# A change to a kernel

A Trainium2 kernel in Tile. Each change is traced through the code before it is run; then its result is given, and at the end why.

## The inputs

From the reference program:

~~~python
D_MODEL = 1024
BATCH = 1
SEQ = 256
DEPTH = 2
N_A_LAYERS = max(1, DEPTH // 2)
N_B_LAYERS = DEPTH - N_A_LAYERS
D_RNN = 1536
N_RNN_BLOCKS = 16
RNN_BLOCK = D_RNN // N_RNN_BLOCKS
CONV_WIDTH = 4
RGLRU_C = 8.0
D_FF = -(-8 * D_MODEL // (3 * 256)) * 256
N_HEADS = 16
N_KV_GROUPS = 4
HEADS_PER_GROUP = N_HEADS // N_KV_GROUPS
D_QK = 96
D_V = 64
ROPE_DIMS = D_QK // 4
ROPE_THETA = 500000.0
CMP_BLOCK = 32
CMP_STRIDE = 16
CMP_HIDDEN = 256
SEL_BLOCK = 64
SEL_TOPK = 8
WINDOW = 512
Q_BLOCK = 128
N_BRANCH = 3
EPS = 1e-6
DEPTH_2 = 1
CHUNK = 64
N_PREV_CHUNKS = 8
BAND = (N_PREV_CHUNKS + 1) * CHUNK
HEAD_DIM = 64
H_A = 8
H_B = 4
V_DIM_B = 2 * HEAD_DIM
W_A = H_A * HEAD_DIM
QK_B = H_B * 2 * HEAD_DIM
W_B = H_B * V_DIM_B
REL_CLIP = 128
N_REL = 2 * REL_CLIP + 1
ROT_DIM = HEAD_DIM // 4
D_FF_2 = 4 * D_MODEL
LN_EPS = 1e-5
RMS_EPS = 1e-5
NEG_INF = -1e30
DEEPNORM_ALPHA = (2.0 * DEPTH_2) ** 0.25
DEEPNORM_BETA = (8.0 * DEPTH_2) ** -0.25
N_GATES = 2
def setup_inputs(seed=0):
    out = dict(first_inputs(seed))
    for name, value in second_inputs(seed + 1).items():
        if name != "x":
            out[name + "_2"] = value
    return out
def setup_inputs(seed=0):
    import zlib
    import numpy as np
    out = dict(_drawn_inputs(seed))
    spreads = {}
    factors = {'norm_g': 3.971,
     'a_conv_b': 3.758,
     'a_b_ra': 8.0,
     'a_b_ix': 8.0,
     'kv_norm_g': 8.0,
     'cmp_pos_k': 8.0,
     'cmp_pos_v': 12.178,
     'b_gate_bias': 52.41,
     'b_gate_2': 6.33,
     'rel_bias_2': 2.995,
     'lambda_q1_2': 8.0,
     'lambda_k1_2': 8.0,
     'lambda_q2_2': 46.568,
     'lambda_k2_2': 36.936,
     'subln_g_2': 5.672,
     'ln1_b_2': 2.708,
     'ln2_b_2': 2.798}
    for name, (base, spread) in spreads.items():
        noise = np.random.default_rng([zlib.crc32(name.encode()), seed]).standard_normal(out[name].shape)
        drawn = base * np.exp(spread * noise) if base else spread * noise
        out[name] = __import__('jax').numpy.asarray(drawn.astype(out[name].dtype))
    for name, factor in factors.items():
        out[name] = (out[name] * factor).astype(out[name].dtype)
    return out
~~~

## The kernel

This version passes the check below. Parts that the changes do not touch are left out, as marked.

~~~python
from contextlib import ExitStack
import numpy as np
import concourse.bass as bass
import concourse.tile as tile
from concourse import mybir
F32 = mybir.dt.float32
F32R = mybir.dt.float32r
I32 = mybir.dt.int32
AF = mybir.ActivationFunctionType
ALU = mybir.AluOpType
AX = mybir.AxisListType
PSUM = bass.MemoryType.PSUM
P = 128
T = 256
DM = 1024
KD = 8
DR = 1536
NR = 12
DFF = 2816
NF = 22
DFF2 = 4096
NF2 = 32
NFK = 4
LAG2 = 7
NH = 16
NG = 4
NC = 15
NEG = -1.0e30
EPS1 = 1e-6
EPS2 = 1e-5
ALPHA = 2.0 ** 0.25
PW = 1024
POOL_HI = {18, 20, 22, 24, 26, 28}
POOL_LO = {5, 132}
QK_SCALE = 96.0 ** -0.5
HM = 72
WARM = 12
FSQ = (3,)
QP0 = ()
QP = {0: (1, 0), 1: (1, 1), 2: (1, 2), 4: (2, 0), 5: (2, 1), 6: (2, 2), 8: (3, 0), 9: (3, 1), 10: (3, 2)}
LAGD = 4
GW = 0
BB = 3
FS = (1, 1)
CV = {}
_cv_n = 0
def _cv(name, n):
    global _cv_n
    CV[name] = _cv_n
    _cv_n += n
for _n, _w in (
    ("g00", 8), ("g01", 8), ("g10", 8), ("g11", 8), ("gkv", 8), ("gfin", 8),
    ("l1g", 8), ("l1b", 8), ("l2g", 8), ("l2b", 8),
    ("cw", 48), ("cb", 12), ("bra", 12), ("bix", 12), ("lam", 12),
    ("bg1", 1), ("bg2", 16), ("sub", 1),
    ("tiny", 1), ("hpi", 1), ("invf", 1), ("bmask", 4), ("sgn2", 1),
):
    _cv(_n, _w)
CB = {}
_cb_n = 0
for _n, _w in (("ident", 128), ("tri", 128), ("cos", 256), ("sin", 256), ("cmk", 32), ("cm01", 32)):
    CB[_n] = _cb_n
    _cb_n += _w
def _perm96(h):
    rest = h * 96 + np.arange(32, 96)
    rope = h * 96 + np.arange(0, 32)
    return rest, rope
def _proj_cols(base, h0):
    rope = np.concatenate([base + _perm96(h)[1] for h in range(h0, h0 + 4)])
    r0 = np.concatenate([base + _perm96(h)[0] for h in (h0, h0 + 1)])
    r1 = np.concatenate([base + _perm96(h)[0] for h in (h0 + 2, h0 + 3)])
    return rope, r0, r1
def stream_order():
    o = []
    km = lambda n: o.extend([(n, i) for i in range(4)])
    km("win_k")
    o.extend([("win", j) for j in (4, 5, 6, 7, 8, 9, 12, 13)])
    o.extend([("gra", 0), ("gix", 0), ("win", 10), ("win", 11), ("gra", 1), ("gix", 1), ("win", 14), ("win", 15),
              ("gra", 2), ("gix", 2), ("win", 16), ("win", 17), ("gra", 3), ("gix", 3), ("win", 18), ("win", 19),
              ("win", 20), ("win", 21), ("wout", 0), ("wout", 1), ("win", 22), ("win", 23)])
    o.extend([("wout", k) for k in range(2, 12)])
    def ffn(l):
        km(f"gu{l}_k")
        for f in range(2, NF):
            o.extend([(f"gu{l}", f), (f"gu{l}", NF + f)])
            if f >= LAGD:
                o.append((f"dn{l}", f - LAGD))
        o.extend([(f"dn{l}", f) for f in range(NF - LAGD, NF)])
    ffn(0)
    km("kv_k")
    o.append(("kv", "vc1"))
    km("v1")
    o.extend([("kv", n) for n in ("ks_rope", "ks_r0", "ks_r1", "kw_rope", "kw_r0", "kw_r1")])
    o.extend([("w1k", i) for i in range(8)])
    o.extend([("w1v", i) for i in range(4)])
    for g in range(4):
        o.extend([("q", g, n) for n in range(3)])
    o.extend([("wo", k) for k in range(8)])
    ffn(1)
    km("qb_k")
    o.extend([("in2", j) for j in range(16, 20)])
    km("vb")
    o.extend([("in2", j) for j in range(0, 8)])
    km("va")
    o.extend([("in2", 24 + j) for j in range(10)])
    o.extend([("wab", 0), ("wab", 1)])
    for m in range(2, 8):
        o.extend([("wo2", m - 2), ("in2", 32 + m), ("wab", m)])
    o.extend([("wo2", 6), ("wo2", 7)])
    km("f1_k")
    o.extend([("f1", f) for f in range(4, LAG2)])
    for f in range(LAG2, NF2):
        o.append(("f2", f - LAG2))
        o.append(("f1", f))
    o.extend([("f2", f) for f in range(NF2 - LAG2, NF2)])
    return o
def pack_stream(d):
    order = stream_order()
    n = len(order) + (len(order) & 1)
    out = np.zeros((n // 2, P, 2, PW), np.float32)
    w_in = d["a_w_in"][0]
    kv = d["kv_w"]
    kc = _proj_cols(0, 0)
    ks = _proj_cols(640, 0)
    kw = _proj_cols(1280, 0)
    kvc = {
        "kc_rope": kc[0], "kc_r0": kc[1], "kc_r1": kc[2],
        "vc0": 384 + np.arange(128), "vc1": 512 + np.arange(128),
        "ks_rope": ks[0], "ks_r0": ks[1], "ks_r1": ks[2],
        "kw_rope": kw[0], "kw_r0": kw[1], "kw_r1": kw[2],
    }
    wv1 = np.concatenate([kv[:, 1024:1280], kv[:, 1664:1920]], 1)
    wq = d["b_w_q"][0]
    in2 = d["w_in_2"][0]
    pk = np.concatenate([np.arange(32, 96), np.arange(0, 32)])
    w1k = d["cmp_w1_k"].reshape(32, 96, 256)[:, pk, :]
    w1v = d["cmp_w1_v"].reshape(16, 128, 256)
    ar = lambda j: np.arange(j * 128, j * 128 + 128)
    def mo(w, cols):
        k = w.shape[0] // 128
        return w[:, cols].reshape(k, 128, 128).transpose(1, 0, 2).reshape(128, k * 128)
    def kmaj(w, cl, i):
        x = np.concatenate([w[i * 256:(i + 1) * 256, c] for c in cl], 1)
        return x.reshape(2, 128, 512).transpose(1, 0, 2).reshape(128, 1024)
    def band(wb, g):
        dn = np.zeros((384, 384), np.float32)
        for i in range(4):
            dn[96 * i:96 * i + 96, 96 * i:96 * i + 96] = wb[4 * g + i]
        return np.concatenate([dn[128 * a:128 * a + 128, 128 * b:128 * b + 128] for b, a in BANDS], 1)
# ... lines 150 to 200 left out
BANDS = ((0, 0), (0, 1), (1, 0), (1, 1), (1, 2), (2, 1), (2, 2))
def pack_small(d):
    cv = np.zeros((P, _cv_n), np.float32)
    def put(name, a):
        a = np.asarray(a, np.float32)
        if a.ndim == 1:
            a = a.reshape(-1, 128).T if a.size >= 128 else a[:, None]
        cv[:a.shape[0], CV[name]:CV[name] + a.shape[1]] = a
# ... lines 209 to 267 left out
    lamv = np.broadcast_to(
        np.concatenate([d["lambda_q1_2"][0], d["lambda_k1_2"][0], d["lambda_q2_2"][0], d["lambda_k2_2"][0]]), (P, 256))
    pos = np.broadcast_to(d["positions_2"].reshape(1, T), (P, T))
    c = np.ascontiguousarray
    l2rows = np.broadcast_to(np.concatenate([d["ln2_g_2"][0], d["ln2_b_2"][0]]), (P, 2 * DM))
    return dict(l2rows=c(l2rows), cv=cv, cb=cb, posk=posk, posv=c(posv), w2k=w2k.reshape(P, 256), w2v=c(w2v).reshape(P, 128),
                wg=c(wg).reshape(P, 384), bias=c(bias).reshape(P, 2048), lamv=c(lamv), pos=c(pos).astype(d["positions_2"].dtype))
class _Gen:
    __slots__ = ("g", "done")
    def __init__(self, g):
        self.g = g
        self.done = False
    def step(self):
        if not self.done:
            try:
                next(self.g)
            except StopIteration:
                self.done = True
class _Locks:
    def __init__(self):
        self.n = {}
    def hold(self, name, cap=1, n=1):
        while self.n.get(name, 0) + n > cap:
            yield
        self.n[name] = self.n.get(name, 0) + n
    def drop(self, name, n=1):
        self.n[name] -= n
class Build:
    locks = _Locks
    RAWB = 4
    SPB = 6
    LA = 4
    LAD = 3
    def __init__(self, ctx, tc, aps, dbg=None):
# ... lines 302 to 311 left out
        self.pool_lo = POOL_LO
        self.pos = 0
        self.gens = []
        mk = lambda name, bufs=1, **k: ctx.enter_context(tc.tile_pool(name=name, bufs=bufs, **k))
# ... lines 316 to 319 left out
    def dump(self, name, src, rows=None):
        k = "dbg_" + name
        if k in self.ap:
            self.nc.sync.dma_start(self.ap[k], src)
    def spawn(self, g, first=False):
        h = _Gen(g)
        self.gens.insert(0 if first else len(self.gens), h)
        return h
    def tick(self):
        for h in list(self.gens):
            h.step()
        self.gens = [h for h in self.gens if not h.done]
    def ensure(self, h):
        n = 0
        while not h.done:
            self.tick()
            n += 1
            assert n < 1000, "stuck"
    def _dma_to(self, c):
        n = (len(self.order) + 1) // 2
        while self.dma_i <= min(c, n - 1):
            i = self.dma_i
            t = self.wp.tile([P, 2, PW], F32, tag="raw", name=f"raw{i}", bufs=self.RAWB)
# ... lines 343 to 350 left out
    def _dims(self, key):
        if key[0] == "w1k":
            return 96, PW
        if key[0] in ("gra", "gix"):
            return P, 896
        return P, PW
    def _hi_to(self, i):
        while self.hi_i <= min(i, len(self.order) - 1):
# ... lines 359 to 362 left out
            hi = self.wp.tile([P, PW], F32R, tag="whi", name=f"whi{j}", bufs=self.SPB)
# ... lines 364 to 369 left out
    def _lo_to(self, i):
        while self.lo_i <= min(i, len(self.order) - 1):
            j = self.lo_i
            self._hi_to(j)
            r, n = self._dims(self.order[j])
            src = self.raw[j // 2][:r, j & 1, :n]
            hi = self.sp[j]
            lo = self.wp.tile([P, PW], F32R, tag="wlo", name=f"wlo{j}", bufs=self.SPB)
            eng = self.nc.gpsimd if j in self.pool_lo else self.nc.vector
            eng.tensor_tensor(lo[:r, :n], src, hi[:r, :n].bitcast(F32), ALU.subtract)
            self.sp[j] = (hi, lo)
            self.lo_i += 1
    def take(self, key):
        i = self.pos
        assert self.order[i] == key, (self.order[i], key)
        self.pos += 1
        self._dma_to((i + self.LA) // 2 + self.LAD)
        self._hi_to(i + self.LA)
        self._lo_to(i + self.LA - 1)
        return self.sp.pop(i)
    def bank(self, i, cols=512, name="ps"):
        return self.psp.tile([P, cols], F32, tag=f"b{i}", name=f"{name}_b{i}", bufs=1)
    def mm(self, out, lhsT, rhs, start, stop):
        self.nc.tensor.matmul(out, lhsT, rhs, start=start, stop=stop, skip_group_check=True)
    def mm3(self, out, w, a, start, stop):
        (wh, wl), (ah, al) = w, a
        self.mm(out, wh, ah, start, False)
        self.mm(out, wh, al, False, False)
        self.mm(out, wl, ah, False, stop)
    def blk(self, w, b):
        s = slice(b * 128, (b + 1) * 128)
        return w[0][:, s], w[1][:, s]
    def m_outer(self, key, out, act, kn=8, w=None, b0=0):
        if w is None:
            w = self.take(key)
        for k in range(kn):
            self.mm3(out, self.blk(w, b0 + k), act(k), k == 0, k == kn - 1)
            if k % 4 == 3:
                self.tick()
    def k_first(self, name, outs, act):
        for i in range(4):
            w = self.take((name, i))
            for kk in range(2):
                k = 2 * i + kk
                for m in range(4):
                    out, first = outs[m]
                    self.mm3(out, self.blk(w, kk * 4 + m), act(k), first and k == 0, k == 7)
                self.tick()
    def k_outer(self, key, accs, act, first, last):
        w = self.take(key)
        for m in range(8):
            out, st = accs[m]
            self.mm3(out, self.blk(w, m), act, first and st, last)
            if m % 4 == 3:
                self.tick()
    def accs_pairs(self, banks):
        ts = [self.bank(b, name="acc") for b in banks]
        out = []
        for m in range(8):
            out.append((ts[m // 2][:, (m & 1) * T:(m & 1) * T + T], m & 1 == 0))
        return ts, out
    def col(self, name, j=0, n=1, rows=slice(0, P)):
        c = CV[name] + j
        return self.cv[rows, c:c + n]
    def load_consts(self):
        nc, ap = self.nc, self.ap
        cp = self.cp
        self.ones = cp.tile([P, P], F32, name="ones")
        nc.gpsimd.memset(self.ones, 1.0)
        self.hT = self.hp.tile([P, KD, T], F32, name="hT")
        self.cv = cp.tile([P, _cv_n], F32, name="cv")
        self.ident = cp.tile([P, 128], F32, name="ident")
        nc.scalar.dma_start(self.hT[:, 0:1], ap["x"][:, 0:1])
        nc.scalar.dma_start(self.cv, ap["cv"])
        warm = cp.tile([P, 1], F32, name="warm")
        nc.scalar.activation(warm, self.ones[:, 0:1], AF.Tanh)
        t = self.wp.tile([P, 2, PW], F32, tag="raw", name="raw0", bufs=self.RAWB)
# ... lines 447 to 460 left out
    def load_consts2(self, pool):
        nc, ap, cp = self.nc, self.ap, self.cp
        self.cb = self.early.tile([P, _cb_n], F32, name="cb")
# ... lines 464 to 466 left out
        self.mb = cp.tile([P, T], F32, name="mb")
        nc.gpsimd.memset(self.mb, 0.0)
        nc.gpsimd.memset(self.mb[0:64, 192:256], NEG)
        self.mq = cp.tile([P, 384], F32, name="mq")
# ... lines 471 to 474 left out
        self.lamv = pool.tile([P, 256], F32, name="lamv")
        nc.scalar.dma_start(self.lamv, ap["lamv"])
        self.posi = pool.tile([P, T], I32, name="posi")
        nc.scalar.dma_start(self.posi, ap["pos"])
    def newton(self, pool, v, n, name, eng=None):
        nc = self.nc
        E = eng or nc.vector
        t = pool.tile([P, n], F32, tag=f"nw_t{n}", name=name + "_t", bufs=2)
        y = pool.tile([P, n], F32, tag=f"nw_y{n}", name=name + "_y", bufs=2)
# ... lines 484 to 495 left out
    def newton1(self, pool, v, name):
        V = self.nc.vector
        c = pool.tile([P, 4], F32, name=name + "_n")
# ... lines 499 to 508 left out
    def colsum(self, ps, c0, s):
        for tt in range(2):
            self.mm(ps[:, c0 + tt:c0 + tt + 1], s[:, tt * 128:(tt + 1) * 128], self.ones[:, 0:1], True, True)
    def diag(self, colt, name):
        out = []
        for tt in range(2):
            dg = self.sm.tile([P, P], F32, tag="diag", name=f"{name}{tt}", bufs=4)
            self.nc.vector.tensor_scalar(dg, self.ident, colt[:, tt:tt + 1], None, ALU.mult)
            out.append(dg)
        return out
    def bcast(self, ps, c0, dgs):
        for tt in range(2):
            self.mm(ps[:, c0 + tt * 128:c0 + tt * 128 + 128], self.ones, dgs[tt], True, True)
    def fold(self, s2, name):
        s = self.sm.tile([P, T], F32, tag="fold", name=name, bufs=2)
        self.nc.gpsimd.tensor_tensor(s, s2[:, 0], s2[:, 1], ALU.add)
        return s
    def rms_stats(self, s, bank, eps, res, name, wait=0):
# ... lines 527 to 531 left out
        v = self.sm.tile([P, 2], F32, tag="var", name=name + "v", bufs=2)
        nc.vector.tensor_scalar(v, ps[:, 0:2], 1.0 / DM, eps, ALU.mult, ALU.add)
        rc = self.newton(self.sm, v, 2, name)
        c = self.sm.tile([P, 2], F32, tag="rcol", name=name + "c", bufs=2)
# ... lines 536 to 542 left out
        r = self.sm.tile([P, T], F32, tag="rrow", name=name + "r", bufs=2)
        nc.scalar.activation(r, ps2[:, 0:T], AF.Copy)
        res["col"], res["row"] = c, r
    def split_act(self, hi, lo, src, g):
        nc = self.nc
        nc.scalar.activation(hi, src, AF.Copy, scale=g)
        nc.vector.scalar_tensor_tensor(lo, src, g, hi.bitcast(F32), ALU.mult, ALU.subtract)
    def act_pair(self, name):
        return [self.hp.tile([P, KD, 258], F32R, tag=t, name=name + t, bufs=1) for t in ("xh", "xl")]
    def residual(self, accs, gname, name, scale_in=None):
        nc = self.nc
        xh, xl = self.act_pair(name)
        tot = self.sm.tile([P, 2, T], F32, tag="sqs", name=name + "s", bufs=1)
        if accs is None:
            return self.first_split(gname, xh, xl, tot)
        def evac(b):
            if b < 4:
                hs = self.hT[:, 2 * b:2 * b + 2]
                nc.vector.tensor_tensor(hs, accs[b].rearrange("p (a t) -> p a t", a=2), hs, ALU.add)
        evac(0)
        for b in range(4):
# ... lines 564 to 569 left out
            else:
                sq = self.sm.tile([P, 2, T], F32, tag="sq", name=f"{name}q{b}", bufs=2)
# ... lines 572 to 576 left out
    def first_split(self, gname, xh, xl, tot):
        nc = self.nc
        for k in range(KD):
            j = k // 2
            if k & 1 == 0:
                hi, lo = (self.wp.tile([P, PW], F32R, tag=t, name=f"{t}{j}", bufs=self.SPB) for t in ("whi", "wlo"))
# ... lines 583 to 594 left out
            if k & 1:
                hs = self.hT[:, k - 1:k + 1]
                sq = tot if k == 1 else self.sm.tile([P, 2, T], F32, tag="sq", name=f"x0q{j}", bufs=2)
# ... lines 598 to 605 left out
    def recurrent(self, ctx):
        nc, tc = self.nc, self.tc
        pool = ctx.enter_context(tc.tile_pool(name="rg", bufs=1))
        V = nc.vector
        sp2, nsp4 = (pool.tile([P, NR], F32, name=n) for n in ("sp2", "nsp4"))
        hb = pool.tile([P, 2 * NR], F32, name="hb")
# ... lines 612 to 620 left out
        def conv_pair(ps, p):
# ... lines 622 to 624 left out
            for c in cs:
                xc[c] = pool.tile([P, T], F32, tag="xc", name=f"xc{c}", bufs=12)
            xb = pool.tile([P, 2, T + 3], F32, tag="xb", name=f"xb{p}", bufs=2)
# ... lines 628 to 638 left out
            h = pool.tile([P, 2, T], F32R, tag="xch", name=f"xch{p}", bufs=4)
# ... lines 640 to 642 left out
            l = pool.tile([P, 2, T], F32R, tag="xcl", name=f"xcl{p}", bufs=4)
# ... lines 644 to 647 left out
        def gate_chain(pss, g):
            c0 = 3 * g
            t2 = pool.tile([P, 3, T], F32, tag="t2", name=f"t2_{g}", bufs=4)
            aa = pool.tile([P, 3, T], F32, tag="aa", name=f"aa_{g}", bufs=3)
            for j in range(3):
                c = c0 + j
                ti = pool.tile([P, T], F32, tag="ti", name=f"ti{c}", bufs=2)
                tr = pool.tile([P, T], F32, tag="tr", name=f"tr{c}", bufs=2)
# ... lines 656 to 671 left out
        def scan(g):
            t2, aa = mid.pop(g)
            V.scalar_tensor_tensor(t2, aa, 1.0, t2, ALU.add, ALU.mult)
            yield
            for j in range(3):
                nc.gpsimd.tensor_tensor(xc[3 * g + j], xc[3 * g + j], t2[:, j], ALU.mult)
            yield
            yield
            for j in range(3):
                V.tensor_tensor_scan(t2[:, j], aa[:, j], xc.pop(3 * g + j), 0.0, ALU.mult, ALU.add)
                rec[3 * g + j] = t2[:, j]
                yield
        def y_pair(ps, p):
            while p > 2 and not yg[p - 3].done:
                yield
            y = pool.tile([P, 2, T], F32, tag="yy", name=f"y{p}", bufs=3)
# ... lines 688 to 691 left out
            t = pool.tile([P, 2, T], F32, tag="yt", name=f"yt{p}", bufs=2)
# ... lines 693 to 707 left out
            h = pool.tile([P, 2, T], F32R, tag="rgh", name=f"rgh{p}", bufs=3)
            l = pool.tile([P, 2, T], F32R, tag="rgl", name=f"rgl{p}", bufs=3)
# ... lines 710 to 715 left out
        def xpair(p, bank):
            ps = self.bank(bank)
            for a in range(2):
                self.m_outer(("win", 2 * p + a), ps[:, a * T:a * T + T], act)
            cg[p] = self.spawn(conv_pair(ps, p))
# ... lines 721 to 737 left out
        def ypair(p, bank):
            ps = self.bank(bank)
            for a in range(2):
                self.m_outer(("win", NR + 2 * p + a), ps[:, a * T:a * T + T], act)
            yg[p] = self.spawn(y_pair(ps, p), True)
# ... lines 743 to 755 left out
        def out_step(c):
            nonlocal ts, accs
            if ts is None:
                ts, accs = self.accs_pairs((6, 7, 0, 1))
            self.ensure(yg[c // 2])
            self.k_outer(("wout", c), accs, rgs.pop(c), c == 0, c == NR - 1)
# ... lines 762 to 768 left out
    def decay(self, pool, sp2, nsp4, hb):
        V = self.nc.vector
        lam = self.col("lam", 0, NR)
        tn = lambda nm, w=NR, dt=F32: pool.tile([P, w], dt, name=nm)
# ... lines 773 to 822 left out
    def ffn(self, l, accs_in, gname, ctx, mb, ab):
        nc, tc = self.nc, self.tc
        V = nc.vector
        pool = ctx.enter_context(tc.tile_pool(name=f"ff{l}", bufs=1))
# ... lines 827 to 833 left out
        def chain(ps, f):
            while not hst.done:
                yield
            fw = pool.tile([P, 2, T], F32, tag="fw", name=f"fw{f}", bufs=3)
# ... lines 838 to 840 left out
            t = pool.tile([P, T], F32, tag="ft", name=f"ft{f}", bufs=3)
# ... lines 842 to 846 left out
            h = pool.tile([P, T], F32R, tag="fh", name=f"fh{f}", bufs=5)
            o = pool.tile([P, T], F32R, tag="fl", name=f"fl{f}", bufs=5)
# ... lines 849 to 855 left out
        def down(f):
            nonlocal ts, accs
            if ts is None:
                ts, accs = self.accs_pairs(ab)
            self.ensure(hs[f])
            self.k_outer((f"dn{l}", f), accs, a_out.pop(f), f == 0, f == NF - 1)
# ... lines 862 to 871 left out
    def nsa(self, accs_in, ctx):
        nc, tc = self.nc, self.tc
        V = nc.vector
        main = ctx.enter_context(tc.tile_pool(name="nsa", bufs=1))
        inner = ExitStack()
        pool = inner.enter_context(tc.tile_pool(name="nsc", bufs=1))
# ... lines 878 to 883 left out
        k_ext = main.tile([P, NG, 528], F32, name="k_ext")
        nc.gpsimd.memset(k_ext, 0.0)
        pcs = [main.tile([P, 2, 4, 32], F32, name=f"pc{i}") for i in range(2)]
        for t in pcs:
            nc.gpsimd.memset(t, 0.0)
        posk = pool.tile([96, 32], F32, name="posk")
        posv = pool.tile([P, 32], F32, name="posv")
        w2k = pool.tile([P, 2, 128], F32, name="w2k")
        w2v = pool.tile([P, 2, 64], F32, name="w2v")
        wg = pool.tile([P, 8, 48], F32, name="wg")
# ... lines 894 to 897 left out
        hbg = pool.tile([48, 1], F32, name="hbg")
        V.tensor_scalar(hbg, self.col("bg1", rows=slice(0, 48)), 0.5, None, ALU.mult)
        kca = pool.tile([96, NG, T], F32, name="kca")
        vT = pool.tile([P, 2, T], F32, name="vT")
        row = lambda r=slice(0, P): st["row"][r]
        def rest_evac(ps, dst, rows_row):
            v = ps.rearrange("p (a t) -> p a t", a=2)
            for a in range(2):
                r = slice(64 * a, 64 * a + 64)
                V.tensor_tensor(dst(a), v[r], rows_row[r].unsqueeze(1).to_broadcast([64, 2, T]), ALU.mult)
        def kcmp_evac():
            while not hst.done:
                yield
            rest_evac(bk[1], lambda a: kca[0:64, a::2], row())
            yield
            for g in range(NG):
                r = slice(32 * g, 32 * g + 32)
                V.tensor_tensor(kca[64:96, g], bk[0][r, 0:T], row(r), ALU.mult)
            V.tensor_tensor(vT[:, 0], bk[0][:, T:], row(), ALU.mult)
# ... lines 917 to 919 left out
        def vc_evac():
            while not hst.done:
                yield
            V.tensor_tensor(vT[:, 1], b2[:, 0:T], row(), ALU.mult)
        hvc = self.spawn(vc_evac())
        def new_block(name):
            p = [pool.tile([P, 16, HM], F32R, tag=t, name=name + t, bufs=2) for t in ("bh", "bl")]
            for t in p:
                nc.gpsimd.memset(t[:, :, 60:HM].bitcast(F32), 0.0)
            return p
        bkk = [new_block("bk0"), new_block("bk1")]
        bvv = []
        def block_split(p, ls, src, rows):
            h, l = p
            nc.scalar.activation(h[rows, ls, 0:60], src, AF.Copy)
            yield
            V.tensor_tensor(l[rows, ls, 0:60], src, h[rows, ls, 0:60].bitcast(F32), ALU.subtract)
        def blocks_k():
            while not hkc.done:
                yield
            for h in range(2):
                for q in range(2):
                    ls = slice(16 * h + 8 * q, 16 * h + 8 * q + 8)
                    src = kca[:, :, 16 * h:16 * h + 240].rearrange("p g (n l) -> p l g n", l=16)[:, 8 * q:8 * q + 8]
                    t = pool.tile([P, 8, 60], F32, tag="blk", name=f"blk{h}{q}", bufs=2)
                    V.tensor_tensor(t[0:96].rearrange("p l (g n) -> p l g n", g=4), src,
                                    posk[:, ls].unsqueeze(2).unsqueeze(3).to_broadcast([96, 8, 4, NC]), ALU.add)
                    yield from block_split(bkk[h], slice(8 * q, 8 * q + 8), t[0:96], slice(0, 96))
        def blocks_v():
# ... lines 949 to 951 left out
            for h in range(2):
                t = pool.tile([P, 8, 60], F32, tag="blk", name=f"blkv{h}", bufs=2)
# ... lines 954 to 968 left out
        vv = main.tile([P, 2, 512], F32, name="vv")
        hvv = self.v_proj("v1", (3, 4), act, vv, st, hst)
        mask12 = [r + 12 if r < 12 else r - 12 if r < 24 else r for r in range(32)]
        def k_evac(psr, pr, c0):
            while not hst.done:
                yield
            u = main.tile([P, T], F32, tag="r_u", name=f"ku{c0}", bufs=2)
            V.tensor_tensor(u, psr[:, 0:T], row(), ALU.mult)
            sh = main.tile([P, T], F32, tag="r_s", name=f"ks{c0}", bufs=2)
# ... lines 978 to 996 left out
        def q_act():
            for k in range(KD):
                self.split_act(qh[:, k, 0:T], ql[:, k, 0:T], self.hT[:, k], self.col("g10", k))
                yield
# ... lines 1001 to 1004 left out
        for i in range(8):
# ... lines 1006 to 1015 left out
            if i == 3:
                bvv.extend(new_block("bv"))
            self.tick()
        self.ensure(hbv)
# ... lines 1020 to 1031 left out
        gTk = pool.tile([P, 2, 60], F32, name="gTk")
        gTv = pool.tile([P, 2, NG, 4, 32], F32, name="gTv")
        nc.gpsimd.memset(gTv, 0.0)
        vpad = main.tile([P, NG, 4, 64], F32, name="vpad")
        gcol = main.tile([P, 2, 48], F32, name="gcol")
        def hidden():
            y = pool.tile([60, 512], F32, tag="hy", name="hy", bufs=1)
            t = pool.tile([60, 512], F32, tag="ht", name="ht", bufs=1)
# ... lines 1040 to 1076 left out
        def gates():
# ... lines 1078 to 1082 left out
            t = pool.tile([48, T], F32, tag="gt", name="gt", bufs=1)
# ... lines 1084 to 1093 left out
        rqc = main.tile([P, 2], F32, name="rqc")
        nrq = main.tile([P, 2, 2], F32, name="nrq")
# ... lines 1096 to 1098 left out
        def q_rope(psr, g):
            qe = q_ext[g] = main.tile([P, 4, T], F32, tag="qe", name=f"qe{g}", bufs=2)
            u = main.tile([P, T], F32, tag="r_u", name=f"qu{g}", bufs=2)
# ... lines 1102 to 1105 left out
            sh = main.tile([P, T], F32, tag="r_s", name=f"qs{g}", bufs=2)
# ... lines 1107 to 1117 left out
        def q_rest(pr, g):
            while g not in q_ext:
                yield
            v = pr.rearrange("p (a t) -> p a t", a=2)
            for a in range(2):
                nc.scalar.activation(q_ext[g][0:64, a::2], v[64 * a:64 * a + 64], AF.Copy)
                yield
        hqe, hqr, qst = {}, {}, {}
        def q_piece(g, n):
            if n == 0:
                qst["r"] = self.bank(3, name="qr")
                self.m_outer(("q", g, 0), qst["r"][:, 0:T], actq)
                hqr[g] = self.spawn(q_rope(qst["r"], g))
            else:
                if n == 1:
                    qst["p"] = self.bank(7, name="qp")
                self.m_outer(("q", g, n), qst["p"][:, (n - 1) * T:n * T], actq)
                if n == 2:
                    hqe[g] = self.spawn(q_rest(qst["p"], g), True)
# ... lines 1137 to 1147 left out
        pool = ctx.enter_context(tc.tile_pool(name="nsb", bufs=1))
# ... lines 1149 to 1153 left out
        def sbank(name):
            b = sbk[0] % 3
            sbk[0] += 1
            return self.bank(b, name=name)
        def soft(yb, xb, h):
            g, j = h // 4, h % 4
            sm = pool.tile([P, 2, 384], F32, tag="sm", name=f"sm{h}", bufs=4)
            mx = pool.tile([P, 4], F32, tag="mx", name=f"mx{h}", bufs=3)
            if j == 0:
                scm[g] = pool.tile([P, 2, 4, NC], F32, tag="scm", name=f"scm{g}", bufs=2)
# ... lines 1164 to 1175 left out
            sums = pool.tile([P, 4], F32, tag="sums", name=f"sums{h}", bufs=3)
# ... lines 1177 to 1196 left out
        def cmp_soft(g):
            e = scm.pop(g)
            ev = e.rearrange("p a j n -> p (a j) n")
            m = pool.tile([P, 8], F32, tag="cmx", name=f"cmx{g}", bufs=2)
# ... lines 1201 to 1222 left out
            t = pool.tile([P, T], F32, tag="pct", name=f"pct{g}", bufs=2)
# ... lines 1224 to 1242 left out
        def transp(h):
            self.ensure(hsm[h])
            sm = pts.pop(h)
            pt = pool.tile([P, 2, 384], F32, tag="pt", name=f"pt{h}", bufs=5)
            for br in range(2):
                ps = self.bank(4 + br, name="pT")
                for i in range(3):
                    nc.tensor.transpose(ps[:, 128 * i:128 * i + 128], sm[:, br, 128 * i:128 * i + 128], self.ident)
                nc.scalar.activation(pt[:, br], ps[:, 0:384], AF.Copy)
            ptt[h] = pt
            turned.add(h)
# ... lines 1254 to 1270 left out
        def o_evac(p):
            oh = pool.tile([P, T], F32R, tag="oh", name=f"oh{p}", bufs=8)
            ol = pool.tile([P, T], F32R, tag="ol", name=f"ol{p}", bufs=8)
            ob = obank.pop(p)
            nc.scalar.activation(oh, ob[:, 0:T], AF.Copy)
            yield
            V.tensor_tensor(ol, ob[:, 0:T], oh.bitcast(F32), ALU.subtract)
            osp[p] = (oh, ol)
# ... lines 1279 to 1326 left out
        def ev():
            while not hst.done:
                yield
            for tt in range(2):
                nc.scalar.activation(dst[:, tt], pss[tt], AF.Copy, scale=st["col"][:, tt:tt + 1])
        return self.spawn(ev(), True)
    def rope2(self, pool):
        nc = self.nc
        G = nc.gpsimd
        tn = lambda n: pool.tile([P, T], F32, name=n)
        a, n, nl = tn("rp_a"), tn("rp_n"), tn("rp_l")
        def pause():
            for _ in range(3):
                yield
# ... lines 1341 to 1375 left out
    def lambda2(self, pool):
        nc = self.nc
        V = nc.vector
        t = pool.tile([P, 2, 64], F32, name="lm_t")
        lv = self.lamv.rearrange("p (a b d) -> p a b d", a=2, b=2)
        V.tensor_tensor(t, lv[:, :, 0], lv[:, :, 1], ALU.mult)
        e = pool.tile([P, 2], F32, name="lm_e")
        V.tensor_reduce(e, t, AX.X, ALU.add)
        nc.scalar.activation(e, e, AF.Exp)
        V.tensor_tensor(self.nlam, e[:, 1:2], e[:, 0:1], ALU.subtract)
        V.tensor_scalar(self.nlam, self.nlam, 0.2, None, ALU.subtract)
    def mixer2(self, accs_in, ctx, keep):
        nc, tc = self.nc, self.tc
        V = nc.vector
        pool = ctx.enter_context(tc.tile_pool(name="mx", bufs=1))
        inner = ExitStack()
        main, pool = pool, inner.enter_context(tc.tile_pool(name="mxa", bufs=1))
# ... lines 1393 to 1398 left out
        qa = pool.tile([P, 8, T], F32, name="qa")
        qb = pool.tile([P, 8, T], F32, name="qb")
# ... lines 1401 to 1403 left out
        ka = pool.tile([P, 4, T], F32, name="ka")
        kb = pool.tile([P, 4, T], F32, name="kb")
        va = pool.tile([P, 2, 512], F32, name="va")
        vb = pool.tile([P, 2, 512], F32, name="vb")
        sub = pool.tile([P, 1], F32, name="sub8")
        V.tensor_scalar(sub, self.col("sub"), 0.8, None, ALU.mult)
        hbg = main.tile([P, 16], F32, name="hbg2")
        V.tensor_scalar(hbg, self.col("bg2", 0, 16), 0.5, None, ALU.mult)
        r8 = pool.tile([P, T], F32, name="r8")
        def scale_row():
            while not hst.done:
                yield
            V.tensor_scalar(r8, st["row"], 0.125, None, ALU.mult)
# ... lines 1417 to 1420 left out
        def rope_pair(ps, rowt, p, is_q):
# ... lines 1422 to 1424 left out
            u = pool.tile([P, 2, T], F32, tag="u2", name=f"u2_{is_q}{p}", bufs=2)
            V.tensor_tensor(u, ps.rearrange("p (a t) -> p a t", a=2), b2(rowt), ALU.mult)
            sh = pool.tile([P, 2, T], F32, tag="sh2", name=f"sh2_{is_q}{p}", bufs=2)
# ... lines 1428 to 1439 left out
        def qa_pair(ps, p):
            while not hr8.done:
                yield
            for a in range(2):
                r = slice(64 * a, 64 * a + 64)
                V.tensor_tensor(qa[r, 4 * p + a:4 * p + 4:2], ps[r].rearrange("p (a t) -> p a t", a=2), b2(r8, r), ALU.mult)
        def ka_pair(ps, p):
            while not hr8.done:
                yield
            V.tensor_tensor(ka[:, 2 * p:2 * p + 2], ps.rearrange("p (a t) -> p a t", a=2), b2(st["row"]), ALU.mult)
        hp = [self.spawn(rope_pair(bk[p], r8, p, 1)) for p in range(2)]
        def pair(j, bank, fn):
            ps = self.bank(bank, name="pj")
            for a in range(2):
                self.m_outer(("in2", j + a), ps[:, a * T:a * T + T], act)
            hp.append(self.spawn(fn(ps), True))
        krow = lambda ps, p: rope_pair(ps, st["row"], p, 0)
        def kgen(p):
            def f(ps):
                def g():
                    while not hr8.done:
                        yield
                    yield from rope_pair(ps, st["row"], p, 0)
                return g()
            return f
# ... lines 1465 to 1467 left out
        def resid2():
            while not hst.done:
                yield
            for k in range(KD):
                V.scalar_tensor_tensor(self.hT[:, k], self.hT[:, k], self.col("gfin", k), st["row"], ALU.mult, ALU.mult)
                yield
                yield
# ... lines 1475 to 1477 left out
        th = main.tile([P, 10, T], F32, name="th")
        oa, ob = {}, {}
        sbk = [0]
        def sbank():
            b = sbk[0] % 3
            sbk[0] += 1
            return self.bank(b, name="s2")
        def scores(q, k, name):
            ps = sbank()
            self.mm(ps[:, 0:128], q[:, 0:128], k[:, 0:128], True, True)
            self.mm(ps[:, 128:384], q[:, 128:256], k, True, True)
            return ps
        def soft(ps, mask, name):
            sm = pool.tile([P, 384], F32, tag="sm2", name="sm" + name, bufs=5)
            mx = pool.tile([P, 2], F32, tag="mx2", name="mx" + name, bufs=4)
            sums = pool.tile([P, 2], F32, tag="su2", name="su" + name, bufs=4)
            V.tensor_tensor_reduce(sm[:, 128:384], ps[:, 128:384], mask, 1.0, -3.0e38, ALU.add, ALU.max, mx[:, 1:2])
            V.tensor_tensor_reduce(sm[:, 0:128], ps[:, 0:128], mask[:, 128:256], 1.0, -3.0e38, ALU.add, ALU.max, mx[:, 0:1])
            V.tensor_scalar(mx, mx, -1.0, None, ALU.mult)
            return sm, mx, sums
        def soft_exp(sm, mx, sums):
            for i, c in ((0, slice(0, 128)), (1, slice(128, 384))):
                nc.scalar.activation(sm[:, c], sm[:, c], AF.Exp, bias=mx[:, i:i + 1], accum_out=sums[:, i:i + 1])
        def transposed(sm, name):
            ps = self.bank(3, name="pT2")
            for i in range(3):
                self.nc.tensor.transpose(ps[:, 128 * i:128 * i + 128], sm[:, 128 * i:128 * i + 128], self.ident)
            pt = pool.tile([P, 384], F32, tag="pt2", name="pt" + name, bufs=2)
            nc.scalar.activation(pt, ps[:, 0:384], AF.Copy)
            return pt
        pva = {}
        bias = {}
        lk = self.locks()
        def load_bias(h):
            if h < 8:
                t = pool.tile([P, T], F32, tag="bias", name=f"bias{h}", bufs=BB)
                nc.gpsimd.dma_start(t, self.ap["bias"][:, h * T:h * T + T])
                nc.gpsimd.memset(t[0:64, 192:256], NEG)
                bias[h] = t
        for h in range(BB):
            load_bias(h)
        def wait(n=1):
            for _ in range(n):
                yield
        def after(hs):
            while not hs or not all(h.done for h in hs):
                yield
        def unit_a(h):
            yield from after(hqk)
            while h not in bias:
                yield
            yield from lk.hold("sm", 5)
            yield from lk.hold("s", 3)
            ps = scores(qa[:, h], ka[:, h // 2], f"a{h}")
            yield
            sm, mx, sums = soft(ps, bias.pop(h), f"a{h}")
            lk.drop("s")
            yield
            load_bias(h + BB)
            soft_exp(sm, mx, sums)
            yield
            V.reciprocal(sums, sums)
            for i, c in ((0, slice(0, 128)), (1, slice(128, 384))):
                V.tensor_scalar(sm[:, c], sm[:, c], sums[:, i:i + 1], None, ALU.mult)
            yield from wait(2)
            yield from lk.hold("pt", 2)
            yield from lk.hold("b3")
            pt = transposed(sm, f"a{h}")
            lk.drop("b3")
            lk.drop("sm")
            yield from wait(2)
            yield from after(hva)
            if h % 2 == 0:
                yield from lk.hold("b4")
                pva[h // 2] = self.bank(4, name="oa")
            while h // 2 not in pva:
                yield
            o = pva[h // 2]
            r = slice(64 * (h % 2), 64 * (h % 2) + 64)
            v = slice(64 * h, 64 * h + 64)
            self.mm(o[r, 0:256], va[:, 0, v], pt[:, 0:256], True, False)
            self.mm(o[r, 128:256], va[:, 1, v], pt[:, 256:384], False, True)
            lk.drop("pt")
            yield
            if h % 2:
                p = h // 2
                oh = main.tile([P, T], F32R, name=f"oah{p}")
                ol = main.tile([P, T], F32R, name=f"oal{p}")
                nc.scalar.activation(oh, o[:, 0:T], AF.Copy)
                yield
                V.tensor_tensor(ol, o[:, 0:T], oh.bitcast(F32), ALU.subtract)
                oa[p] = (oh, ol)
                lk.drop("b4")
        def unit_b(h):
            sl = []
            yield from lk.hold("sm", 5, 2)
            for u in range(2):
                yield from lk.hold("s", 3)
                ps = scores(qb[:, 2 * h + u], kb[:, h], f"b{h}{u}")
                yield
                sl.append(soft(ps, self.mb, f"b{h}{u}"))
                lk.drop("s")
                yield
                soft_exp(*sl[-1])
            yield
            (s1, _, d1), (s2, _, d2) = sl
            V.reciprocal(d1, d1)
            V.reciprocal(d2, d2)
            V.tensor_scalar(d2, d2, self.nlam, None, ALU.mult)
            for i, c in ((0, slice(0, 128)), (1, slice(128, 384))):
                V.tensor_scalar(s2[:, c], s2[:, c], d2[:, i:i + 1], None, ALU.mult)
                V.scalar_tensor_tensor(s1[:, c], s1[:, c], d1[:, i:i + 1], s2[:, c], ALU.mult, ALU.add)
            yield from wait(2)
            self.dump(f"w{h}", s1)
            self.dump(f"s2{h}", s2)
            yield from lk.hold("pt", 2)
            yield from lk.hold("b3")
            pt = transposed(s1, f"b{h}")
            lk.drop("b3")
            lk.drop("sm", 2)
            yield from wait(2)
            yield from lk.hold("on", 2)
            yield from lk.hold("b5")
            o = self.bank(5, name="ob")
            v = slice(128 * h, 128 * h + 128)
            self.mm(o[:, 0:128], pt[:, 0:128], vb[:, 0, v], True, True)
            self.mm(o[:, 128:256], pt[:, 128:256], vb[:, 0, v], True, False)
            self.mm(o[:, 128:256], pt[:, 256:384], vb[:, 1, v], False, True)
            lk.drop("pt")
            yield
            on = pool.tile([P, 2, 128], F32, tag="on", name=f"on{h}", bufs=2)
            ss = pool.tile([P, 2], F32, tag="ss", name=f"ss{h}", bufs=2)
            for i in (1, 0):
                nc.scalar.activation(on[:, i], o[:, 128 * i:128 * i + 128], AF.Square, accum_out=ss[:, i:i + 1])
            yield
            V.tensor_scalar(ss, ss, 1.0 / 128, EPS2, ALU.mult, ALU.add)
            r = self.newton(pool, ss, 2, f"nb{h}", nc.gpsimd)
            yield from wait(2)
            for i in range(2):
                nc.scalar.activation(on[:, i], o[:, 128 * i:128 * i + 128], AF.Copy, scale=r[:, i:i + 1])
            lk.drop("b5")
            yield from wait(2)
            self.dump(f"on{h}", on)
            yield from lk.hold("b3")
            ps = self.bank(3, name="obT")
            for i in range(2):
                nc.tensor.transpose(ps[:, 128 * i:128 * i + 128], on[:, i], self.ident)
            lk.drop("on")
            yield
            oh = main.tile([P, T], F32R, name=f"obh{h}")
            ol = main.tile([P, T], F32R, name=f"obl{h}")
# ... lines 1629 to 1632 left out
            V.scalar_tensor_tensor(ov(ol), src, sub, ov(oh.bitcast(F32)), ALU.mult, ALU.subtract)
            lk.drop("b3")
            ob[h] = (oh, ol)
        def gate_evac(ps, j):
            t = th[:, 2 * j:2 * j + 2]
            V.tensor_tensor(t, ps.rearrange("p (a t) -> p a t", a=2), b2(st["row"]), ALU.mult)
            yield
            if j == 0:
                yield from wait(GW)
                lk.drop("b4")
            for a in range(2):
                k = 2 * j + a
                nc.scalar.activation(th[:, k], th[:, k], AF.Tanh, bias=hbg[:, k:k + 1], scale=0.5)
        self.dump("vb", vb)
        self.dump("qb", qb)
        self.dump("kb", kb)
        self.dump("cos2", self.cos2)
        self.dump("sin2", self.sin2)
        self.dump("nlam", self.nlam)
        hu, hgt, hqk, hva = [], [], [], []
        start = lambda u: hu.append(self.spawn(u))
        gbs = {}
        def gate_tile(pos):
            j, a = pos // 2, pos & 1
            if a == 0:
                if j == 0:
                    lk.n["b4"] = 1
                gbs[0] = self.bank((4, 6, 7, 6, 7)[j], name="gb")
            self.m_outer(("in2", 24 + pos), gbs[0][:, a * T:a * T + T], act)
            if a:
                hgt.append(self.spawn(gate_evac(gbs[0], j), True))
        start(unit_b(0))
        pair(0, 6, lambda ps: qa_pair(ps, 0))
        pair(2, 7, lambda ps: qa_pair(ps, 1))
        start(unit_b(1))
        pair(4, 6, lambda ps: ka_pair(ps, 0))
        pair(6, 7, lambda ps: ka_pair(ps, 1))
        hqk.extend(hp[nrope:])
        start(unit_b(2))
        start(unit_a(0))
        start(unit_a(1))
        start(unit_b(3))
        hva.append(self.v_proj("va", (6, 7), act, va, st, hst))
        start(unit_a(2))
        start(unit_a(3))
        hres = self.spawn(resid2())
        for pos in range(10):
            gate_tile(pos)
            if pos < 4:
                start(unit_a(4 + pos))
        for h in hu + hgt + [hres]:
            self.ensure(h)
        mg, hm = {}, {}
        for p in range(4):
            self.dump(f"oah{p}", oa[p][0].bitcast(F32))
            self.dump(f"obh{p}", ob[p][0].bitcast(F32))
        inner.close()
        pool = ctx.enter_context(tc.tile_pool(name="mxm", bufs=1))
        mps = {}
        def merge_gen(gs, m):
            t = pool.tile([P, 2, T], F32, tag="mg", name=f"mg{m}", bufs=2)
            if m < 2:
                tb = th[:, 8 + m]
            else:
                tb = pool.tile([P, T], F32, tag="thb", name=f"thb{m}", bufs=2)
                V.tensor_tensor(tb, gs[:, 0:T], st["row"], ALU.mult)
                yield
                nc.scalar.activation(tb, tb, AF.Tanh, bias=hbg[:, 8 + m:9 + m], scale=0.5)
            while m not in mps:
                yield
            ps = mps.pop(m)
            V.scalar_tensor_tensor(t[:, 0], th[:, m], 1.0, ps[:, 0:T], ALU.add, ALU.mult)
            V.scalar_tensor_tensor(t[:, 1], tb, 1.0, ps[:, T:], ALU.add, ALU.mult)
            yield
            nc.gpsimd.tensor_tensor(t[:, 0], t[:, 0], t[:, 1], ALU.add)
            yield
            h = pool.tile([P, T], F32R, tag="mgh", name=f"mgh{m}", bufs=3)
            l = pool.tile([P, T], F32R, tag="mgl", name=f"mgl{m}", bufs=3)
            nc.scalar.activation(h, t[:, 0], AF.Copy)
            yield
            V.tensor_tensor(l, t[:, 0], h.bitcast(F32), ALU.subtract)
            mg[m] = (h, l)
        def merge(m):
            gs = None
            if m >= 2:
                gs = self.bank(2 + 2 * (m & 1), name="gs")
                self.m_outer(("in2", 32 + m), gs[:, 0:T], act)
            hm[m] = self.spawn(merge_gen(gs, m))
            w = self.take(("wab", m))
            ps = self.bank(3 + 2 * (m & 1), name="mg")
            self.m_outer(None, ps[:, T:], lambda k: ob[k], kn=4, w=w, b0=4)
            self.m_outer(None, ps[:, 0:T], lambda k: oa[k], kn=4, w=w)
            mps[m] = ps
        ts = None
        def out_step(k):
            nonlocal ts, accs
            if ts is None:
                ts, accs = self.accs_pairs((0, 1, 6, 7))
            self.ensure(hm[k])
            self.k_outer(("wo2", k), accs, mg.pop(k), k == 0, k == 7)
# ... lines 1733 to 1741 left out
    def ln_stats(self, s1, s2, bank, eps, res, name, wait=0):
# ... lines 1743 to 1745 left out
        V = nc.vector
# ... lines 1747 to 1749 left out
        m = self.sm.tile([P, 4], F32, tag="lnm", name=name + "m", bufs=2)
        V.tensor_scalar(m, ps[:, 0:4], 1.0 / DM, None, ALU.mult)
        v = self.sm.tile([P, 2], F32, tag="var", name=name + "v", bufs=2)
# ... lines 1753 to 1764 left out
        o = self.sm2.tile([P, 2, T], F32, tag="lnrow", name=name + "r", bufs=1)
        nc.scalar.activation(o, ps2.rearrange("p (a t) -> p a t", a=2), AF.Copy)
        res["mu"], res["r"] = o[:, 0], o[:, 1]
    def ffn2(self, accs_in, ctx):
        nc, tc = self.nc, self.tc
        V = nc.vector
        pool = ctx.enter_context(tc.tile_pool(name="f2", bufs=1))
# ... lines 1772 to 1774 left out
        s1 = self.sm2.tile([P, 2, T], F32, tag="s1", name="ln1s1", bufs=1)
        s2 = self.sm.tile([P, 2, T], F32, tag="sqs", name="ln1s2", bufs=1)
        def evac(b):
            if b < 4:
                ys = y[:, 2 * b:2 * b + 2]
                V.scalar_tensor_tensor(ys, ys, 2.0 * ALPHA, accs_in[b].rearrange("p (a t) -> p a t", a=2), ALU.mult, ALU.add)
        evac(0)
        for b in range(4):
# ... lines 1783 to 1793 left out
            else:
                sq = self.sm.tile([P, 2, T], F32, tag="sq", name=f"l1q{b}", bufs=2)
# ... lines 1796 to 1807 left out
        ag = pool.tile([P, 16], F32, name="ag")
        V.tensor_scalar(ag, self.col("l1g", 0, 16), ALPHA, None, ALU.mult)
        gB = pool.tile([P, 2, DM], F32, name="gB")
        nc.gpsimd.dma_start(gB, self.ap["l2rows"].rearrange("p (a n) -> p a n", a=2))
        def chain(ps, f):
            while not hst.done or f - 1 not in begun and f:
                yield
            gb = pool.tile([P, 2], F32, tag="gb", name=f"gb{f}", bufs=6)
            V.tensor_copy(gb, ps[:, 256:258])
            t = pool.tile([P, T], F32, tag="t", name=f"t{f}", bufs=6)
# ... lines 1818 to 1823 left out
            h = pool.tile([P, T], F32R, tag="hh", name=f"hh{f}", bufs=8)
            l = pool.tile([P, T], F32R, tag="hl", name=f"hl{f}", bufs=8)
# ... lines 1826 to 1831 left out
        def resid():
            while not hst.done:
                yield
            for b in range(4):
                ys = y[:, 2 * b:2 * b + 2]
                bc = lambda t: t.unsqueeze(1).to_broadcast([P, 2, T])
                nc.gpsimd.tensor_tensor(ys, ys, bc(st["mu"]), ALU.subtract)
                yield
                nc.gpsimd.tensor_tensor(ys, ys, bc(st["r"]), ALU.mult)
                yield
                for k in (2 * b, 2 * b + 1):
                    nc.scalar.activation(y[:, k], y[:, k], AF.Identity, bias=ag[:, 8 + k:9 + k], scale=ag[:, k:k + 1])
        hres = self.spawn(resid())
        ub = [6, 7, 1, 0]
        def up(f):
            ps = self.bank(ub[f % 4], name="f")
            self.m_outer(("f1", f), ps[:, 0:258], act)
            hs[f] = self.spawn(chain(ps, f))
# ... lines 1850 to 1852 left out
        def prod(tt, hf, w, h, first, last):
            s, c = slice(tt * P, tt * P + P), slice(hf * 512, hf * 512 + 512)
            o = acc[tt][hf]
            self.mm(o, h[0][:, s], w[0][:, c], first, False)
            self.mm(o, h[1][:, s], w[0][:, c], False, False)
            self.mm(o, h[0][:, s], w[1][:, c], False, last)
# ... lines 1859 to 1871 left out
        def add_resid(k):
            for tt in range(2):
                o = acc[tt][k // 4][:, (k % 4) * P:(k % 4) * P + P]
                self.mm(o, y[:, k, tt * P:tt * P + P], self.ident, False, False)
# ... lines 1876 to 1888 left out
        def finish(tt, bs):
            mv = pool.tile([P, 2], F32, name=f"mv{tt}")
            V.bn_aggr(mv, bs)
            o = pool.tile([P, DM], F32, name=f"o{tt}")
            sm = pool.tile([P, 2], F32, name=f"ve{tt}")
# ... lines 1894 to 1910 left out
        stats = [pool.tile([P, 2, 6], F32, name=f"bs{tt}") for tt in range(2)]
# ... lines 1912 to 1925 left out
    def run(self):
        nc, tc = self.nc, self.tc
        with ExitStack() as top:
            self.sm = top.enter_context(tc.tile_pool(name="sm", bufs=1))
# ... lines 1930 to 1933 left out
            self.cos2 = self.cp.tile([P, T], F32, name="cos2")
            self.sin2 = self.cp.tile([P, T], F32, name="sin2")
            self.nlam = self.cp.tile([P, 1], F32, name="nlam")
            es = ExitStack()
            self.early = es.enter_context(tc.tile_pool(name="early", bufs=1))
            with ExitStack() as c:
                pl = c.enter_context(tc.tile_pool(name="rp", bufs=1))
# ... lines 1941 to 1950 left out
            with ExitStack() as c:
                self.ffn2(acc, c)
        assert self.pos == len(self.order)
def build(tc, aps):
    with ExitStack() as ctx:
        b = Build(ctx, tc, aps)
        with tc.manual_schedule():
            b.run()
def _arrays(inputs):
    d = {k: np.asarray(v) for k, v in inputs.items()}
    a = pack_small(d)
    a["ws"] = pack_stream(d)
    a["x"] = np.ascontiguousarray(d["x"][0].T.reshape(8, 128, 256).transpose(1, 0, 2))
    return a
def kernel(**inputs):
    import concourse.bacc as bacc
    from concourse.bass_utils import run_bass_kernel_spmd
    arrays = _arrays(inputs)
    nc = bacc.Bacc("TRN2", target_bir_lowering=False, num_devices=1)
    aps = {k: nc.dram_tensor(k + "_in", v.shape, mybir.dt.from_np(v.dtype), kind="ExternalInput").ap() for k, v in arrays.items()}
    aps["out"] = nc.dram_tensor("out_t", (T, DM), F32, kind="ExternalOutput").ap()
    with tile.TileContext(nc) as tc:
        build(tc, aps)
    r = run_bass_kernel_spmd(nc, [{k + "_in": v for k, v in arrays.items()}], core_ids=[0])
    o = np.asarray(r.results[0]["out_t"])
    return o[None]
~~~

## The check

Each version is built for the chip and then run in the instruction-level simulator with its race detector on. The run must end, and the outputs must be finite and agree with the reference within bounds. A version can fail by a data race, a semaphore race, a deadlock, NaN or inf, wrong values, a read of memory that it has not written, or a refusal by the build. The simulator fills memory that was never written with NaN and refuses most reads of bytes that still belong to an earlier tile. Tile gives a tile its slot at its first write; tiles of one tag take their slots in the order in which the code first writes them, while other ready work may be reordered; a deadlock over slots is found when the kernel is built.

## Change 1, to the kernel above

~~~diff
--- before.py
+++ after.py
@@ -102,7 +102,7 @@
     km("vb")
     o.extend([("in2", j) for j in range(0, 8)])
     km("va")
-    o.extend([("in2", 24 + j) for j in range(10)])
+    o.extend([("in2", 24 + j) for j in range(8)])
     o.extend([("wab", 0), ("wab", 1)])
     for m in range(2, 8):
         o.extend([("wo2", m - 2), ("in2", 32 + m), ("wab", m)])
@@ -1676,7 +1676,7 @@
         start(unit_a(2))
         start(unit_a(3))
         hres = self.spawn(resid2())
-        for pos in range(10):
+        for pos in range(8):
             gate_tile(pos)
             if pos < 4:
                 start(unit_a(4 + pos))
~~~

### Trace

1. Hunk 1, `stream_order`: the list `("in2", 24 + j)` shrinks from 10 keys to 8, so keys 32 and 33 leave the weight stream; this touches the packed array `ws` and the tags `raw`, `whi` and `wlo`. Hunk 2, `mixer2`: `for pos in range(10)` becomes `range(8)`, so `gate_tile(8)` and `gate_tile(9)` vanish; this touches one PSUM bank use, one `gate_evac`, and the tile `th`.

2. Do stream and consumer still agree? `take` asserts `self.order[i] == key`. Trips pos 0, 4 and 7 ask for `("in2", 24)`, `("in2", 28)` and `("in2", 31)`, and the list now ends at 31. `merge(0)` then takes `("wab", 0)` and `merge(1)` takes `("wab", 1)`; for m = 2 the key is `("in2", 34)`, listed as `32 + m`. Packing and consumption both use `stream_order()`. The two sequences match, and the final `self.pos == len(self.order)` holds for this part.

3. Does the shorter stream disturb pairing? `n = len(order) + (len(order) & 1)` falls by 2, so the parity is unchanged, and later positions move by 2, keeping `j & 1`. `POOL_LO` contains 132 and `POOL_HI` reaches 28. The first km plus 8 plus 22 plus 10 entries make 44, one `ffn` adds 4 + 40 + 22 = 66, giving 110. Entry 132 therefore lies in the kv/w1 region, well ahead of mixer2. No listed index shifts.

4. Which waits go with the removed block? The loop has j = pos // 2 = 0, 1, 2, 3 on banks 4, 6, 7, 6. The removed j = 4 used bank 7. The lock `b4` is set at j = 0 by `lk.n["b4"] = 1` and dropped in `gate_evac` under `if j == 0`, which remains. All of `unit_a(4)` to `unit_a(7)` still start, since they need pos < 4. The following `for h in hu + hgt + [hres]` ensures every spawned generator; with fewer ticks from `m_outer`, `ensure` supplies them. No hang appears here.

5. Who writes `th`? It is `main.tile([P, 10, T], F32, name="th")`, 10 × 256 × 4 = 10240 bytes per partition. The only printed writer is `gate_evac`: `t = th[:, 2 * j:2 * j + 2]` through a VectorE multiply, then a Tanh in place on `th[:, k]`, k = 2j + a. For j = 0 this covers columns 0 and 1, for j = 2 columns 4 and 5, for j = 3 columns 6 and 7. Columns 8 and 9 were j = 4, and nothing writes them now. There is no memset of `th` in the printed lines.

6. Does anything still read columns 8 and 9? In `merge_gen`, `if m < 2:` gives `tb = th[:, 8 + m]`, so m = 0 reads column 8 and m = 1 column 9. For m = 2 to 7 the branch computes `tb` anew from `gs`, with its own Tanh. In `merge`, `if m >= 2` gates the projection, so m = 0 and 1 get no replacement: `gs` is None. The read is `V.scalar_tensor_tensor(t[:, 1], tb, 1.0, ps[:, T:], ALU.add, ALU.mult)`. Could left-out lines near 1733 avoid these merges? `out_step(k)` ensures `hm[k]` and runs `k_outer(("wo2", k), ...)`, and the stream carries wo2 0 and 1 as well as wab 0 and 1, so both merges must run.

7. What do those bytes hold? The pool `mx` is opened in `mixer2`, after the pools of earlier stages such as `rg`, `ff0` and `nsa` were opened under their own contexts; the exact addresses are set in lines left out of `run`. Either the bytes last belonged to an earlier stage's tile, which the simulator refuses to read, or they were never written and hold NaN. Both are reads of bytes that the tile `th` never received. The generation of the instruction is legal in shape: `[P, T]` against `ps[:, T:]`, one PSUM input.

8. Would another fault come first? Columns 0 to 7 are written before their reads: the ensure over `hgt` precedes the merges, and Tile tracks the dependencies. The first m = 0 merge meets column 8 before any output is formed. The fault does not depend on the schedule, since no writer exists on any order. NaN at the output would be only a later consequence. The forecast is a refused read of uninitialised `th[:, 8]` on VectorE.

Verdict before the run: it reads memory that it has not written, or goes out of bounds (chance of passing: 2 in 100).

### Result

The version read memory that it had not written, or went out of bounds.

~~~text
RuntimeError: Attempt to read data for sbuf tensor th_9061 (id: 1126) accessed memory that's potentially conflicting with
  - ft19_8316 (line 841, 
~~~

## Why change 1 failed

Another version passed the same check. Against the failing version:

~~~diff
--- before.py
+++ after.py
@@ -41,6 +41,7 @@
 LAGD = 4
 GW = 0
 BB = 3
+OAB = (4, 5, 4, 5)
 FS = (1, 1)
 CV = {}
 _cv_n = 0
@@ -102,7 +103,7 @@
     km("vb")
     o.extend([("in2", j) for j in range(0, 8)])
     km("va")
-    o.extend([("in2", 24 + j) for j in range(8)])
+    o.extend([("in2", 24 + j) for j in range(10)])
     o.extend([("wab", 0), ("wab", 1)])
     for m in range(2, 8):
         o.extend([("wo2", m - 2), ("in2", 32 + m), ("wab", m)])
@@ -1548,8 +1549,9 @@
             yield from wait(2)
             yield from after(hva)
             if h % 2 == 0:
-                yield from lk.hold("b4")
-                pva[h // 2] = self.bank(4, name="oa")
+                bn = OAB[h // 2]
+                yield from lk.hold(f"b{bn}")
+                pva[h // 2] = self.bank(bn, name="oa")
             while h // 2 not in pva:
                 yield
             o = pva[h // 2]
@@ -1567,7 +1569,7 @@
                 yield
                 V.tensor_tensor(ol, o[:, 0:T], oh.bitcast(F32), ALU.subtract)
                 oa[p] = (oh, ol)
-                lk.drop("b4")
+                lk.drop(f"b{OAB[p]}")
         def unit_b(h):
             sl = []
             yield from lk.hold("sm", 5, 2)
@@ -1676,7 +1678,7 @@
         start(unit_a(2))
         start(unit_a(3))
         hres = self.spawn(resid2())
-        for pos in range(8):
+        for pos in range(10):
             gate_tile(pos)
             if pos < 4:
                 start(unit_a(4 + pos))
~~~

The merge reads two gate columns that the change stopped producing. `th` is `main.tile([P, 10, T], F32, name="th")`, and its only printed writer is `gate_evac`, through `t = th[:, 2 * j:2 * j + 2]` and then the in-place Tanh.

With `for pos in range(8)`, j = pos // 2 ends at 3, so columns 0 to 7 are written. Columns 8 and 9 belonged to j = 4 and get nothing. `merge_gen` still takes `tb = th[:, 8 + m]` for m < 2, and only m >= 2 computes its own `tb` from `gs`.

Bytes in these columns therefore still belong to an earlier tile. The message names `th` as the tensor read and `ft19`, an `ft` temporary of `ffn`, as an owner in conflict. As printed, cut off, it names no column or reading instruction; the likely first read is the VectorE `scalar_tensor_tensor` of m = 0 on column 8.

The repair's `range(10)` in the stream and in the loop restores `gate_tile(8)` and `gate_tile(9)`. Both are needed, because `take` asserts the stream order. That cures the fault, since the columns again hold the gate values.

The rule, refusal of bytes still belonging to an earlier tile, comes from the check's statement and the message. By the code a chip would be harmed too (not run): outputs m = 0 and 1 would be gated by stale data.

The trace in hindsight. The forecast was right. Steps 5 and 6 decided it: the writer covers columns 0 to 7, while `tb = th[:, 8 + m]` still reads 8 and 9. Step 4 overstates the closing loop: it lists only `hu`, `hgt` and `hres`, while the handles in `hqk` and `hva` are waited for inside `unit_a`. Recounted, 4 + 8 + 22 + 10 is 44, a layer of `ffn` adds 66, and entry 132 is the last `w1k`.

Step 7 left open whether the bytes were stale or never written, since the pool addresses rest on left-out lines. The result settles it as bytes of an earlier tile, `ft19`. The column and engine named in step 8 follow from the code; the printed message confirms neither.

To carry over. When a loop that fills slices of a shared tile is shortened, list the slices it still writes and compare them with every later reader, including a special branch such as `m < 2`. A stream order shortened consistently with the loop does not show that the data is still produced.
